# A change to a kernel

A Trainium2 kernel in Tile for eight cores. Each change is traced through the code before it is run; then its result is given, and at the end why.

## The inputs

From the reference program:

~~~python
D_MODEL = 2048
BATCH = 1
SEQ = 256
DEPTH = 1
CHUNK = 64
Q_BLOCK = 128
D_MIX = D_MODEL
M_HEADS = 4
M_DV = D_MIX // 2 // M_HEADS
M_DQK = M_DV // 2
M_QK = 2 * M_HEADS * M_DQK
CONV_W = 4
A_HEADS = 4
A_DV = D_MIX // 2 // A_HEADS
A_DQK = A_DV // 2
D_FF = -(-8 * D_MODEL // (3 * 256)) * 256
RMS_EPS = 1e-6
NEG = -1e30
IN_SIZES = (M_QK, M_HEADS * M_DV, M_HEADS * M_DV, M_HEADS, M_HEADS,
            A_HEADS * 2 * A_DQK, A_HEADS * 2 * A_DQK, A_HEADS * A_DV)
N_IN = sum(IN_SIZES)
kernel_name = 'hymba_mlstm_diffattn_block'
_drawn_inputs = setup_float32
def setup_float32(seed: int = 0) -> dict:
    key = jax.random.key(0)
    ks = jax.random.split(key, 20)
    f32 = jnp.float32
    def nrm(k, shape, scale):
        return jax.random.normal(k, shape, f32) * scale
    return {
        'x': nrm(ks[0], (BATCH, SEQ, D_MODEL), 1.0),
        'norm1_w': 1.0 + nrm(ks[1], (DEPTH, D_MODEL), 0.02),
        'w_in': nrm(ks[2], (DEPTH, D_MODEL, N_IN), D_MODEL ** -0.5),
        'conv_w': nrm(ks[3], (DEPTH, CONV_W, M_QK), CONV_W ** -0.5),
        'conv_b': nrm(ks[4], (DEPTH, M_QK), 0.02),
        'i_bias': nrm(ks[5], (DEPTH, M_HEADS), 0.1),
        'f_bias': jnp.linspace(3.0, 6.0, M_HEADS, dtype=f32)[None, :] + nrm(ks[6], (DEPTH, M_HEADS), 0.1),
        'm_norm_w': 1.0 + nrm(ks[7], (DEPTH, M_HEADS, M_DV), 0.02),
        'q_norm_w': 1.0 + nrm(ks[8], (DEPTH, A_DQK), 0.02),
        'k_norm_w': 1.0 + nrm(ks[9], (DEPTH, A_DQK), 0.02),
        'lambda_q1': nrm(ks[10], (DEPTH, A_DQK), 0.1),
        'lambda_k1': nrm(ks[11], (DEPTH, A_DQK), 0.1),
        'lambda_q2': nrm(ks[12], (DEPTH, A_DQK), 0.1),
        'lambda_k2': nrm(ks[13], (DEPTH, A_DQK), 0.1),
        'a_norm_w': 1.0 + nrm(ks[14], (DEPTH, A_HEADS, A_DV), 0.02),
        'w_out': nrm(ks[15], (DEPTH, D_MIX, D_MODEL), D_MIX ** -0.5),
        'norm2_w': 1.0 + nrm(ks[16], (DEPTH, D_MODEL), 0.02),
        'w_gate': nrm(ks[17], (DEPTH, D_MODEL, D_FF), D_MODEL ** -0.5),
        'w_up': nrm(ks[18], (DEPTH, D_MODEL, D_FF), D_MODEL ** -0.5),
        'w_down': nrm(ks[19], (DEPTH, D_FF, D_MODEL), D_FF ** -0.5),
    }
def setup_float32(seed=0):
    import zlib
    import numpy as np
    out = dict(_drawn_inputs(seed))
    spreads = {}
    factors = {'conv_b': 8.0,
     'i_bias': 8.0,
     'm_norm_w': 8.0,
     'q_norm_w': 4.743,
     'k_norm_w': 4.469,
     'a_norm_w': 5.546,
     'norm2_w': 4.558}
    for name, (base, spread) in spreads.items():
        noise = np.random.default_rng([zlib.crc32(name.encode()), seed]).standard_normal(out[name].shape)
        drawn = base * np.exp(spread * noise) if base else spread * noise
        out[name] = __import__('jax').numpy.asarray(drawn.astype(out[name].dtype))
    for name, factor in factors.items():
        out[name] = (out[name] * factor).astype(out[name].dtype)
    return out
def setup_inputs():
    return {k: jnp.asarray(v).astype(jnp.bfloat16) for k, v in setup_float32(0).items()}
~~~

## The kernel

This version passes the check below. Parts that the changes do not touch are left out, as marked.

~~~python
import math
import numpy as np
import concourse.bass as bass
from concourse import mybir
from concourse.libnrt import (
    PhysicalAddress,
    get_dma_mask_from_physical,
    logical_to_physical_core_id,
)
BF = mybir.dt.bfloat16
F32 = mybir.dt.float32
I32 = mybir.dt.int32
AF = mybir.ActivationFunctionType
ALU = mybir.AluOpType
AX = mybir.AxisListType.X
ET = mybir.EngineType
D = 2048
KT = 16
EPS = 1e-6
NEGBIG = -1e30
LAM_INIT = 0.8 - 0.6 * math.exp(-0.3 * 0)
ALL8 = ("core_a", "core_b", "hbm")
def input_shard_spec():
    return {
        "w_out": (None, None, ALL8),
        "w_gate": (None, None, ALL8),
        "w_up": (None, None, ALL8),
        "w_down": (None, None, ALL8),
        "norm2_w": (None, ALL8),
    }
def _flags():
    t = np.zeros((8, 8), np.float32)
    for r in range(8):
        p, j = r >> 1, r & 1
        t[r, 0] = 1.0 - j
        t[r, 1] = float(j)
        t[r, 2 + p] = 1.0
    return t
def kernel(tc, ins, outs):
    nc = tc.nc
    V, A, P, G, S = nc.vector, nc.scalar, nc.tensor, nc.gpsimd, nc.sync
    pid = nc.partition_id()
    def rng(e, lo, hi):
        return e.with_bounds(min_val=lo, max_val=hi, guaranteed_mod_val=0, out_of_modulus=1)
    pp_, jj = rng(pid >> 1, 0, 3), rng(pid & 1, 0, 1)
    gg, hh = rng(pid >> 2, 0, 1), rng((pid >> 1) & 1, 0, 1)
    import contextlib
    with contextlib.ExitStack() as es:
# ... lines 49 to 51 left out
        def T(shape, dt, name):
            return cp.tile(shape, dt, name=name)
        def W(shape, dt, name, bufs=2):
            return wp.tile(shape, dt, name=name, tag=name, bufs=bufs)
        def PS(name, dt=F32):
            return ps.tile([128, 512 if dt == F32 else 1024], dt, name=name, tag="ps")
        ENG = {ET.PE, ET.Activation, ET.DVE, ET.Pool, ET.SP}
# ... lines 59 to 61 left out
        wA, wC, wB = [cp.tile([128, KT, 256], BF, name=n, tag="w8", bufs=3) for n in ("wA", "wC", "wB")]
# ... lines 63 to 70 left out
        offC = rng((1 - jj) * (2048 + pp_ * 256) + jj * offW, 0, 2816)
        onesb = T([128, 128], BF, "onesb")
        V.memset(onesb[:], 1.0)
        n1r = T([16, 128], BF, "n1r")
        qkr = T([2, 128], BF, "qkr")
        cwr = T([8, 128], BF, "cwr")
        fl = T([128, 8], F32, "fl")
        ifb = T([128, 2, 4], BF, "ifb")
        vec = T([10, 128], BF, "vec")
        cbr = T([1, 256], BF, "cbr")
        flags_d = nc.inline_tensor(_flags(), "flags_tab")
        S.dma_start(out=x_sb[:, 0, 0:1024], in_=xv[:, 0, 0:1024])
        S.dma_start(out=n1r[:], in_=ins["norm1_w"][0].rearrange("(k p) -> k p", p=128))
        S.dma_start(out=x_sb[:, 0, 1024:2048], in_=xv[:, 0, 1024:2048])
        chain = []
        dmy = T([128, 1], F32, "dummy")
        A.activation(dmy[:], onesb[:, 0:1], AF.Sqrt)
        A.dma_start(out=fl[:], in_=flags_d[bass.ds(pid, 1), :].to_broadcast([128, 8]))
        chain.append(A.dma_start(out=wA[:, 0:4, :], in_=win[:, 0:4, bass.ds(offA, 256)]))
        A.dma_start(out=qkr[0:1, :], in_=ins["q_norm_w"][0:1, :])
        A.dma_start(out=qkr[1:2, :], in_=ins["k_norm_w"][0:1, :])
        small = [
            (wG8[:], win[:, :, 3072:3080]),
            (vec[6:7, :], ins["lambda_q1"][0:1, :]),
            (vec[7:8, :], ins["lambda_k1"][0:1, :]),
            (vec[8:9, :], ins["lambda_q2"][0:1, :]),
            (vec[9:10, :], ins["lambda_k2"][0:1, :]),
        ]
        def wdma(out, in_, n_small=0):
            d = S.dma_start(out=out, in_=in_)
            if len(chain) >= 6:
                tc.add_manual_dep(
# ... lines 103 to 112 left out
        for s in range(1, 4):
            wdma(wA[:, 4 * s : 4 * s + 4, :], win[:, 4 * s : 4 * s + 4, bass.ds(offA, 256)], 1 if s == 3 else 0)
        for s in range(4):
            wdma(wC[:, 4 * s : 4 * s + 4, :], win[:, 4 * s : 4 * s + 4, bass.ds(offC, 256)], 1)
# ... lines 117 to 133 left out
        wd = [cp.tile([128, 8, 2, 256], BF, name=f"wd{c}", tag="w8", bufs=3) for c in range(3)]
# ... lines 135 to 143 left out
        G.affine_select(out=id32[:], in_=id32[:], compare_op=ALU.not_equal, fill=1.0, base=0,
                        pattern=[[-1, 128]], channel_multiplier=1)
        idb = T([128, 128], BF, "idb")
# ... lines 147 to 154 left out
        junk = cp.tile([128, D], BF, name="junk", tag="junk", bufs=1)
        vc1 = T([128, 16], F32, "vc1")
        qkc = T([128, 2], F32, "qkc")
        vcb = T([128, 8], F32, "vcb")
        wcol = T([128, 1], F32, "wcol")
        vc = T([128, 10], F32, "vc")
        g2 = vc[:, 0:2]
        dg = T([128, 8, 128], BF, "dg")
        selm, sela, oh = fl[:, 0:1], fl[:, 1:2], fl[:, 2:6]
        xT = [T([128, KT, 128], BF, f"xT{b}") for b in range(2)]
        r1 = T([128, 2], F32, "r1")
        epsr = T([128, 2], F32, "epsr")
        r1b = [T([128, 128], F32, f"r1b{b}") for b in range(2)]
        ct = T([128, 2, 3 + 256], BF, "ct")
# ... lines 169 to 194 left out
        cc = es.enter_context(
            tc.collective(replica_groups=[list(range(8))], shared_outs=shared, sems=18)
        )
        sems = list(cc.sems)
        G.dma_start(out=ifb[:, 0, :], in_=ins["i_bias"][0:1, :].to_broadcast([128, 4]))
        G.dma_start(out=ifb[:, 1, :], in_=ins["f_bias"][0:1, :].to_broadcast([128, 4]))
        G.memset(ones32[:], 1.0)
        G.memset(zero32[:], 0.0)
        G.affine_select(out=tri32[:], in_=ones32[:], compare_op=ALU.is_ge, fill=0.0, base=0,
                        pattern=[[1, 128]], channel_multiplier=-1)
        G.affine_select(out=trim[:], in_=zero32[:, 0:128], compare_op=ALU.is_ge, fill=-NEGBIG, base=0,
                        pattern=[[1, 128]], channel_multiplier=-1)
        def late_loads():
            G.dma_start(out=cbr[:], in_=ins["conv_b"][0:1, bass.ds(offW, 256)])
            G.dma_start(out=vec[0:2, :], in_=ins["norm2_w"][0].rearrange("(k p) -> k p", p=128))
            for i, nm in enumerate(("m_norm_w", "a_norm_w")):
                G.dma_start(out=vec[2 + 2 * i : 4 + 2 * i, :],
                            in_=ins[nm][0, bass.ds(pp_, 1), :].rearrange("o (u p) -> (o u) p", p=128))
        def hm_zero():
            G.memset(hm[0][2][:], 0.0)
            G.memset(hm[1][2][:], 0.0)
        def rsqrt(out, v, n):
            h = W([128, n], F32, f"rs_h{n}")
            t = W([128, n], F32, f"rs_t{n}")
            V.tensor_scalar(out.bitcast(I32), v.bitcast(I32), -0.5, 1597463007.0, ALU.mult, ALU.add)
            V.tensor_scalar(h[:], v, -0.5, None, ALU.mult)
            for _ in range(2):
                for c in range(n):
                    V.scalar_tensor_tensor(t[:, c : c + 1], out[:, c : c + 1], h[:, c : c + 1], out[:, c : c + 1],
                                           ALU.mult, ALU.mult)
                V.scalar_tensor_tensor(out, t[:], 1.5, out, ALU.add, ALU.mult)
        def ag(dst, src, pat="R p f -> S p R f"):
            sem = sems.pop(0)
            inc = cc.remote_dma_broadcast_einops(dst, src, remote_sem=sem, repeat=pat)
            cc.wait_inc(sem, inc, acquire=[dst])
        def send_A(b):
            sem = sems.pop(0)
            for arm in tc.SwitchCoreId([ET.Pool]):
                pd = logical_to_physical_core_id(arm.logical ^ 1, arm.node_id_4, trn_type="TRN2")
                mask = get_dma_mask_from_physical(arm.pa.phys, pd)
                assert bin(mask).count("1") == 16
                cc.remote_dma(rA[b][:], sA[b][:],
                              remote_sem=sem,
                              pid=PhysicalAddress.from_phys(pd).pnc, routing_id=arm.pa.rid, dma_engine_mask=mask)
            cc.wait_inc(sem, 16, acquire=[rA[b][:]])
        def send_C(b):
            sem = sems.pop(0)
            for arm in tc.SwitchCoreId([ET.Pool]):
                lg = arm.logical
                base, i = lg - lg % 4, lg % 4
                for u in range(2):
                    dst = base + 2 * u + (0 if i & 1 else 1)
                    pd = logical_to_physical_core_id(dst, arm.node_id_4, trn_type="TRN2")
                    mask = get_dma_mask_from_physical(arm.pa.phys, pd)
# ... lines 249 to 253 left out
        def warm(n):
            p_ = PS("warm")
            for _ in range(n):
                P.matmul(p_[:, 0:128], onesb[:], onesb[:], start=True, stop=True)
        def n1_cols():
            p_ = PS("pn1", BF)
            P.transpose(p_[:, 0:16], n1r[:], idb[0:16, 0:16])
            V.tensor_copy(vc1[:], p_[:, 0:16])
            V.memset(mrow[:], 0.0)
            V.memset(ct[:, :, 0:3], 0.0)
            V.memset(mrow[:, 0, 0:64], 1.0)
            V.memset(mrow[:, 1, 64:128], NEGBIG)
        def proj_T(b, c, act=False):
            p_ = PS("pxT", BF)
            for i in range(4):
                k = 4 * c + i
                P.transpose(p_[:, i * 128 : i * 128 + 128], x_sb[:, b, k * 128 : k * 128 + 128], idb[:])
            if not act:
                V.tensor_tensor(out=xT[b][:, 4 * c : 4 * c + 4, :],
                                in0=p_[:, 0:512].rearrange("p (k t) -> p k t", k=4),
                                in1=vc1[:, 4 * c : 4 * c + 4].unsqueeze(2).to_broadcast([128, 4, 128]), op=ALU.mult)
            else:
                for i in range(4):
                    A.activation(xT[b][:, 4 * c + i, :], p_[:, i * 128 : i * 128 + 128], AF.Copy,
                                 scale=vc1[:, 4 * c + i : 4 * c + i + 1])
        epst = T([128, 1], F32, "epst")
        V.memset(epst[:], EPS)
        ssxs = [T([128, 2], F32, f"ssx{b}") for b in range(2)]
        def x_sq(b, h):
            A.activation(junk[:, 0:1024], x_sb[:, b, h * 1024 : h * 1024 + 1024], AF.Square,
                         accum_out=ssxs[b][:, h : h + 1])
        def x_fin(b):
            ssx = ssxs[b]
            vx = W([128, 1], F32, "vx")
            V.tensor_tensor(out=vx[:], in0=ssx[:, 0:1], in1=ssx[:, 1:2], op=ALU.add)
            if b == 0:
                sq = W([128, 1], F32, "sqx")
                A.activation(sq[:], vx[:], AF.Sqrt, scale=1.0 / D, bias=epst[:])
                V.tensor_scalar(epsr[:, b : b + 1], vx[:], EPS / D, EPS * EPS, ALU.mult, ALU.add)
                return lambda: V.reciprocal(r1[:, b : b + 1], sq[:])
            else:
                V.tensor_scalar(vx[:], vx[:], 1.0 / D, EPS, ALU.mult, ALU.add)
                V.tensor_scalar(epsr[:, b : b + 1], vx[:], EPS, None, ALU.mult)
                rsqrt(r1[:, b : b + 1], vx[:], 1)
        def gates_mm(b):
            pg = PS("pg")
            for k in range(KT):
                P.matmul(pg[:, 0:2], xT[b][:, k, :], wsel[:, k, :], start=(k == 0), stop=(k == KT - 1))
            return pg
        def r1_diag(b):
            d = W([128, 128], F32, "d1")
            V.tensor_scalar(d[:], id32[:], r1[:, b : b + 1], None, ALU.mult)
            return d
        def r1_rows(b, d):
            p_ = PS("pr1")
            P.matmul(p_[:, 0:128], ones32[:], d[:], start=True, stop=True)
            A.activation(r1b[b][:], p_[:, 0:128], AF.Copy)
        gt = T([128, 2, 2], F32, "gt")
        spt = T([128, 2], F32, "spt")
        pfs = T([128, 2], F32, "pfs")
        ea = T([128, 2, 128], F32, "ea")
        def gates_a(b, pg):
            V.scalar_tensor_tensor(gt[:, b, :], pg[:, 0:2], r1[:, b : b + 1], bif[:], ALU.mult, ALU.add)
            A.activation(spt[:, b : b + 1], gt[:, b, 1:2], AF.Softplus, scale=-1.0)
        def gates_f(b):
            pf = PS("pf")
            P.matmul(pf[:, 0:1], tri32[:], spt[:, b : b + 1], start=True, stop=(b == 0))
            if b == 1:
                P.matmul(pf[:, 0:1], ones32[:], spt[:, 0:1], start=False, stop=True)
            V.tensor_copy(pfs[:, b : b + 1], pf[:, 0:1])
            V.tensor_tensor(out=acol[:, b : b + 1], in0=gt[:, b, 0:1], in1=pf[:, 0:1], op=ALU.add)
        def gates_b(b):
            da = W([128, 128], F32, "da")
            V.tensor_scalar(da[:], id32[:], acol[:, b : b + 1], None, ALU.mult)
            return da
        def gates_c(b, da):
            pa = PS("pa")
            P.matmul(pa[:, 0:128], ones32[:], da[:], start=True, stop=True)
            V.tensor_tensor_scan(out=Mb[:, b, :], data0=zero32[:, 0:128], data1=pa[:, 0:128],
                                 initial=(NEGBIG if b == 0 else Mb[:, 0, 127:128]), op0=ALU.add, op1=ALU.max)
            V.tensor_tensor(out=ea[:, b, :], in0=Mb[:, b, :], in1=trim[:], op=ALU.add)
            A.activation(Et[b][:, b, :], ea[:, b, :], AF.Exp, scale=-1.0, bias=acol[:, b : b + 1])
        def gates_d(b):
            mc = W([128, 1], F32, "mc")
            jk = W([128, 128], F32, "jk")
            V.scalar_tensor_tensor(jk[:], Mb[:, b, :], 1.0, id32[:], ALU.mult, ALU.mult, accum_out=mc[:])
            V.tensor_tensor(out=mc[:], in0=pfs[:, b : b + 1], in1=mc[:], op=ALU.subtract)
            V.tensor_scalar(mc[:], mc[:], 47.0, None, ALU.min)
            A.activation(em[:, b : b + 1], mc[:], AF.Exp)
            if b == 1:
                A.activation(Et[1][:, 0, :], Mb[:, 1, :], AF.Exp, scale=-1.0, bias=acol[:, 0:1])
        wsel = T([128, KT, 2], BF, "wsel")
        bif = T([128, 2], F32, "bif")
        cm = T([128, 1], F32, "cm")
        SC = 128 ** -0.5
        def sel_prep():
            p_ = PS("pqk", BF)
            P.transpose(p_[:, 0:2], qkr[:], idb[0:2, 0:2])
            V.tensor_copy(qkc[:], p_[:, 0:2])
            sm = T([128, 2], F32, "sm")
            V.tensor_scalar(sm[:, 0:1], selm, SC, None, ALU.mult)
            V.tensor_scalar(cm[:], selm, 0.25 * SC, None, ALU.mult)
            V.tensor_scalar(sm[:, 1:2], qkc[:, 1:2], sela, None, ALU.mult)
            V.scalar_tensor_tensor(wcol[:], qkc[:, 0:1], sm[:, 0:1], sm[:, 1:2], ALU.mult, ALU.add)
        def gate_prep():
            tw = T([128, KT * 2, 4], F32, "tw")
            V.tensor_tensor(out=tw[:], in0=wG8[:].rearrange("p k (a h) -> p (k a) h", a=2),
                            in1=oh.unsqueeze(1).to_broadcast([128, KT * 2, 4]), op=ALU.mult)
            with nc.allow_low_precision(reason="one nonzero term"):
                V.tensor_reduce(out=wsel[:].rearrange("p k a -> p (k a)"), in_=tw[:], axis=AX, op=ALU.add)
        def bias_prep():
            tb2 = T([128, 2, 4], F32, "tb2")
            V.tensor_tensor(out=tb2[:], in0=ifb[:], in1=oh.unsqueeze(1).to_broadcast([128, 2, 4]), op=ALU.mult)
            V.tensor_reduce(out=bif[:], in_=tb2[:], axis=AX, op=ALU.add)
        def vec_cols():
            p_ = PS("pv", BF)
            P.transpose(p_[:, 0:10], vec[:], idb[0:10, 0:10])
            V.tensor_copy(vc[:], p_[:, 0:10])
        def conv_diag():
            p_ = PS("pcw", BF)
            P.transpose(p_[:, 0:8], cwr[:], idb[0:8, 0:8])
            V.tensor_copy(vcb[:], p_[:, 0:8])
            for i in range(8):
                A.activation(dg[:, i, :], idb[:], AF.Copy, scale=vcb[:, i : i + 1])
        gcol = T([128, 2, 2], F32, "gcol")
        nlam = T([128, 1], F32, "nlam")
        def lam_prep():
            hs = T([128, 2], F32, "hs")
            V.tensor_scalar(hs[:, 0:1], selm, 0.5, None, ALU.mult)
            V.tensor_scalar(hs[:, 1:2], sela, 1.0 - LAM_INIT, None, ALU.mult)
            V.tensor_scalar(gcol[:, 0, :], vc[:, 2:4], hs[:, 0:1], None, ALU.mult)
            V.scalar_tensor_tensor(gcol[:, 1, :], vc[:, 4:6], hs[:, 1:2], gcol[:, 0, :], ALU.mult, ALU.add)
            lp = T([128, 2], F32, "lp")
            V.tensor_tensor(out=lp[:], in0=vc[:, 6:10:2], in1=vc[:, 7:10:2], op=ALU.mult)
            return lp
        def lam_b(lp):
            pl = PS("pl")
            P.matmul(pl[:, 0:2], ones32[:], lp[:], start=True, stop=True)
            le = T([128, 2], F32, "le")
            A.activation(le[:], pl[:, 0:2], AF.Exp)
            V.tensor_tensor(out=nlam[:], in0=le[:, 1:2], in1=le[:, 0:1], op=ALU.subtract)
            V.tensor_scalar(nlam[:], nlam[:], LAM_INIT, None, ALU.subtract)
        def proj(b, w, name, k0=0, k1=KT, p_=None):
            p_ = p_ or PS(name)
            for k in range(k0, k1):
                P.matmul(p_[:, 0:256], xT[b][:, k, :], w[:, k, :], start=(k == 0), stop=(k == KT - 1))
            return p_
        def A_norm(b, pA, mid=None):
            ssa = W([128, 2], F32, "ssa")
            jk = W([128, 128], BF, "jka")
            for c in range(2):
                A.activation(jk[:], pA[:, c * 128 : c * 128 + 128], AF.Square, accum_out=ssa[:, c : c + 1])
            if mid:
                mid()
            ra = W([128, 2], F32, "ra")
            if b == 0:
                sr = W([128, 2], F32, "sra")
                A.activation(sr[:], ssa[:], AF.Sqrt, scale=1.0 / 128, bias=epsr[:, b : b + 1])
                V.reciprocal(ra[:], sr[:])
            else:
                va = W([128, 2], F32, "va")
                V.tensor_scalar(va[:], ssa[:], 1.0 / 128, epsr[:, b : b + 1], ALU.mult, ALU.add)
                rsqrt(ra[:], va[:], 2)
            an = W([128, 256], F32, "an")
            V.tensor_tensor(out=an[:].rearrange("p (c d) -> p c d", c=2),
                            in0=pA[:, 0:256].rearrange("p (c d) -> p c d", c=2),
                            in1=ra[:].unsqueeze(2).to_broadcast([128, 2, 128]), op=ALU.mult)
            return an
        def A_send(b, an):
            pt = PS("ptA")
            for c in range(2):
                P.transpose(pt[:, c * 128 : c * 128 + 128], an[:, c * 128 : c * 128 + 128], id32[:])
            V.tensor_scalar(sA[b][:].rearrange("p c t -> p (c t)"), pt[:, 0:256], wcol[:], None, ALU.mult)
            send_A(b)
        def C_proj(b, k0=0, k1=KT, p_=None):
            p_ = p_ or [PS("pC"), PS("pC")]
            for k in range(k0, k1):
                for u in range(2):
                    P.matmul(p_[u][:, 0:128], wC[:, k, u * 128 : u * 128 + 128], xT[b][:, k, :],
                             start=(k == 0), stop=(k == KT - 1))
            return p_
        def C_evac(b, p_):
            for u in range(2):
                V.tensor_tensor(out=ct[:, u, 3 + b * 128 : 131 + b * 128], in0=p_[u][:, 0:128], in1=r1b[b][:], op=ALU.mult)
        def C_conv(b, mid=None):
            py = PS("py")
            for u in range(2):
                o = py[:, u * 128 : u * 128 + 128]
                P.matmul(o, cbr[:, u * 128 : u * 128 + 128], onesb[0:1, 0:128], start=True, stop=False)
                for w in range(4):
                    P.matmul(o, dg[:, 4 * u + w, :],
                             ct[:, u, b * 128 + w : b * 128 + w + 128], start=False, stop=(w == 3))
            if mid:
                mid()
            th = W([128, 256], F32, "thc")
            A.activation(th[:], py[:, 0:256], AF.Tanh, scale=0.5)
            V.scalar_tensor_tensor(sC[b][:].rearrange("p u t -> p (u t)"), th[:], 1.0, py[:, 0:256], ALU.add, ALU.mult)
            send_C(b)
        def o_gate(b):
            tg = W([128, 2, 128], BF, "tg")
            A.activation(tg[:], ct[:, :, 3 + b * 128 : 131 + b * 128], AF.Tanh, scale=0.5)
            for u in range(2):
                V.tensor_scalar(wgT[b][:, u, :], tg[:, u, :], gcol[:, 0, u : u + 1], gcol[:, 1, u : u + 1], ALU.mult, ALU.add)
        def B_evac(b, pB):
            A.activation(vt[:, b, :], pB[:, 0:256], AF.Copy, scale=r1[:, b : b + 1])
        def M_qk(b):
            K = 128 * (b + 1)
            nb = b + 1
            pS = PS("pS")
            for c in range(2):
                for s in range(nb):
                    o = pS[:, c * K + s * 128 : c * K + s * 128 + 128]
                    P.matmul(o, rA[b][:, c, :], sA[s][:, c, :], start=True, stop=(s < b))
                    if s == b:
                        P.matmul(o, mrow[:, 0, :], mrow[:, 1, :], start=False, stop=True)
            return pS
        def M_max(b, pS):
            K = 128 * (b + 1)
            mx = W([128, 2], F32, "mx")
            V.tensor_reduce(out=mx[:], in_=pS[:, 0 : 2 * K].rearrange("p (c k) -> p c k", c=2), axis=AX, op=ALU.max,
                            negate=True)
            return mx
        def M_exp(b, pS, mx):
            K = 128 * (b + 1)
            e = W([128, 2, K], BF, f"e{b}", 1)
            rs_ = W([128, 2], F32, "rsum")
            for c in (1, 0):
                A.activation(e[:, c, :], pS[:, c * K : (c + 1) * K], AF.Exp, bias=mx[:, c : c + 1],
                             accum_out=rs_[:, c : c + 1])
            return e, rs_
        def M_pr(b, e, rs_):
            K = 128 * (b + 1)
            co = W([128, 1], F32, "co")
            rc = W([128, 1], F32, "rc")
            V.reciprocal(rc[:], rs_[:, 1:2])
            V.scalar_tensor_tensor(co[:], rs_[:, 0:1], nlam[:], rc[:], ALU.mult, ALU.mult)
            pr = W([128, K], BF, f"pr{b}", 1)
            V.scalar_tensor_tensor(pr[:], e[:, 1, :], co[:], e[:, 0, :], ALU.mult, ALU.add)
            rsa = W([128, 1], F32, "rsa")
            V.tensor_scalar(rsa[:], rs_[:, 0:1], sela, None, ALU.mult)
            return pr, rsa
        def M_w(b):
            K = 128 * (b + 1)
            pM = PS("pM")
            for s in range(b + 1):
                P.matmul(pM[:, s * 128 : s * 128 + 128], rC[s][:, 1, :], rC[b][:, 0, :], start=True, stop=True)
            return pM
        def M_wt(b, pM):
            K = 128 * (b + 1)
            wt = W([128, K], BF, f"wt{b}", 1)
            V.scalar_tensor_tensor(wt[:], pM[:, 0:K], cm[:], Et[b][:].rearrange("p s t -> p (s t)"), ALU.mult, ALU.mult)
            return wt
        def M_blend(b, pr, wt):
            K = 128 * (b + 1)
            pP = PS("pP", BF)
            for s in range(b + 1):
                P.transpose(pP[:, s * 128 : s * 128 + 128], pr[:, s * 128 : s * 128 + 128], idb[:])
            cbm = W([128, K], BF, f"cbm{b}", 1)
            V.scalar_tensor_tensor(cbm[:], pP[:, 0:K], sela, wt[:], ALU.mult, ALU.add)
            return cbm
        def M_pv(b, cbm, rsa, mid=None):
            pO = PS("pO")
            pN = PS("pN")
            for s in range(b + 1):
                P.matmul(pN[:, 0:1], cbm[:, s * 128 : s * 128 + 128], onesb[:, 0:1], start=(s == 0), stop=(s == b))
                P.matmul(pO[:, 0:256], cbm[:, s * 128 : s * 128 + 128], vt[:, s, :], start=(s == 0), stop=(s == b))
            if mid:
                mid()
            jk = W([128, 256], BF, "jkm")
            ssm = W([128, 1], F32, "ssm")
            A.activation(jk[:], pO[:, 0:256], AF.Square, accum_out=ssm[:])
            dn = W([128, 1], F32, "dn")
            V.scalar_tensor_tensor(dn[:], pN[:, 0:1], -1.0, em[:, b : b + 1], ALU.mult, ALU.max)
            V.tensor_tensor(out=dn[:], in0=pN[:, 0:1], in1=dn[:], op=ALU.max)
            V.scalar_tensor_tensor(dn[:], dn[:], selm, rsa[:], ALU.mult, ALU.add)
            e2 = W([128, 1], F32, "e2")
            V.scalar_tensor_tensor(e2[:], dn[:], EPS, dn[:], ALU.mult, ALU.mult)
            vm = W([128, 1], F32, "vm")
            V.scalar_tensor_tensor(vm[:], ssm[:], 1.0 / 256, e2[:], ALU.mult, ALU.add)
            rm = W([128, 1], F32, "rm")
            rsqrt(rm[:], vm[:], 1)
            y = W([128, 256], BF, "y")
            V.tensor_scalar(y[:], pO[:, 0:256], rm[:], None, ALU.mult)
            return y
        def M_send(b, y):
            pY = PS("pY", BF)
            for u in range(2):
                P.transpose(pY[:, u * 128 : u * 128 + 128], y[:, u * 128 : u * 128 + 128], idb[:])
            V.tensor_tensor(out=mixT[b][:].rearrange("p u t -> p (u t)"), in0=pY[:, 0:256],
                            in1=wgT[b][:].rearrange("p u t -> p (u t)"), op=ALU.mult)
            ag(mixall[b][:].rearrange("p r u t -> p r (u t)"), mixT[b][:].rearrange("p u t -> p (u t)"))
        def O_mm(b, u):
            pX = PS("pX")
            P.matmul(pX[:, 0:128], xo[:, b, u * 128 : u * 128 + 128], idb[:], start=True, stop=False)
            for r in range(8):
                for u2 in range(2):
                    kt = (r & 1) * 8 + (r >> 1) * 2 + u2
                    P.matmul(pX[:, 0:128], wo[:, kt, u * 128 : u * 128 + 128], mixall[b][:, r, u2, :], start=False,
                             stop=(r == 7 and u2 == 1))
            return pX
        def O_evac(b, u, pX, sq):
            if u == 0:
                sq = W([128, 2, 128], BF, "sq")
            A.activation(sq[:, u, :], pX[:, 0:128], AF.Square)
            V.tensor_scalar(x1m[b][:, 64 * u : 64 * u + 64].bitcast(BF), pX[:, 0:128], g2[:, u : u + 1], None, ALU.mult)
            return sq
        def O_send(b, pXs, sq):
            pq = PS("pq")
            for u in range(2):
                P.matmul(pq[:, 0:1], sq[:, u, :], onesb[:, 0:1], start=(u == 0), stop=(u == 1))
            V.tensor_copy(x1m[b][:, 128:129], pq[:, 0:1])
            ag(x1all[b][:], x1m[b][:])
            x1t = W([128, 256], BF, "x1t")
            for u in range(2):
                A.activation(x1t[:, u * 128 : u * 128 + 128], pXs[u][:, 0:128], AF.Copy)
            return x1t
        def out_proj(b):
            p0 = O_mm(b, 0)
            sq = O_evac(b, 0, p0, None)
            p1 = O_mm(b, 1)
            O_evac(b, 1, p1, sq)
            return [p0, p1], sq
        def out_res(b, x1t):
            pR = PS("pR", BF)
            for u in range(2):
                P.transpose(pR[:, u * 128 : u * 128 + 128], x1t[:, u * 128 : u * 128 + 128], idb[:])
            A.activation(x1r[b][:], pR[:, 0:256], AF.Copy)
        def norm2(b):
            s2 = W([128, 1], F32, "s2")
            V.tensor_reduce(out=s2[:], in_=x1all[b][:, :, 128:129].rearrange("p r o -> p (r o)"),
                            axis=AX, op=ALU.add)
            V.tensor_scalar(s2[:], s2[:], 1.0 / D, EPS, ALU.mult, ALU.add)
            r2 = W([128, 1], F32, "r2")
            rsqrt(r2[:], s2[:], 1)
            V.tensor_scalar(r2h[b][:], r2[:], 0.5, None, ALU.mult)
            d2 = W([128, 128], F32, "d2")
            V.tensor_scalar(d2[:], id32[:], r2[:], None, ALU.mult)
            return d2
        def norm2_rows(b, d2):
            p2 = PS("p2")
            P.matmul(p2[:, 0:128], ones32[:], d2[:], start=True, stop=True)
            A.activation(r2b[b][:], p2[:, 0:128], AF.Copy)
        wl = cp.tile([128, KT, 128], BF, name="wl", tag="junk", bufs=1)
        def wl_prep():
            for i in range(2):
                V.tensor_copy(wl[:, :, 64 * i : 64 * i + 64], wgu[:, :, i, 640:704])
        def ffn_chunk(b, c, hooks=(), kouter=False):
            hooks = list(hooks)
            def hook():
                if hooks:
                    h = hooks.pop(0)
                    if h:
                        h()
            if kouter:
# ... lines 608 to 619 left out
                for t in range(2):
                    V.tensor_tensor(out=tg[:, t, :], in0=pk[t][:, 0:128], in1=r2b[b][:], op=ALU.mult)
                A.activation(th[:], tg[:], AF.Tanh, scale=0.5)
                V.scalar_tensor_tensor(th[:], th[:], 1.0, tg[:], ALU.add, ALU.mult)
                for t in range(2):
                    V.tensor_tensor(out=hm[b][c][:, t, :], in0=th[:, t, :], in1=pk[2 + t][:, 0:128], op=ALU.mult)
                ag(hall[b][c][:].rearrange("p r a t -> p r (a t)"), hm[b][c][:].rearrange("p a t -> p (a t)"))
                return
            pg = PS("pG")
            if c < 2:
# ... lines 630 to 644 left out
            else:
# ... lines 646 to 652 left out
                ul = W([64, 128], F32, "ul")
                A.activation(ul[:], pg[64:128, 256:384], AF.Copy)
                tg = W([128, 2, 128], F32, "ftg")
                V.tensor_tensor(out=tg[:, 0, :], in0=pg[:, 0:128], in1=r2b[b][:], op=ALU.mult)
                V.tensor_tensor(out=tg[0:64, 1, :], in0=pg[0:64, 256:384], in1=r2b[b][0:64, :], op=ALU.mult)
                th = W([128, 2, 128], F32, "fth")
                A.activation(th[:, 0, :], tg[:, 0, :], AF.Tanh, scale=0.5)
                A.activation(th[0:64, 1, :], tg[0:64, 1, :], AF.Tanh, scale=0.5)
                V.scalar_tensor_tensor(th[:, 0, :], th[:, 0, :], 1.0, tg[:, 0, :], ALU.add, ALU.mult)
                V.scalar_tensor_tensor(th[0:64, 1, :], th[0:64, 1, :], 1.0, tg[0:64, 1, :], ALU.add, ALU.mult)
                V.tensor_tensor(out=hm[b][2][:, 0, :], in0=th[:, 0, :], in1=pg[:, 128:256], op=ALU.mult)
                V.tensor_tensor(out=hm[b][2][0:64, 1, :], in0=th[0:64, 1, :], in1=ul[:], op=ALU.mult)
            ag(hall[b][c][:].rearrange("p r a t -> p r (a t)"), hm[b][c][:].rearrange("p a t -> p (a t)"))
        def down(b):
            pD = PS("pD")
            n = 0
            for c in range(3):
                for t in range(2):
                    ft = 2 * c + t
                    kk = 64 if ft == 5 else 128
                    for r in range(8):
                        P.matmul(pD[:, 0:256], hall[b][c][0:kk, r, t, :], wd[c][0:kk, r, t, :], start=(n == 0), stop=(n == 47))
                        n += 1
            V.scalar_tensor_tensor(om[b][:], pD[:, 0:256], r2h[b][:], x1r[b][:], ALU.mult, ALU.add)
            A.activation(oall[b][:, 0, :], om[b][:], AF.Copy)
            gather(b)
            S.dma_start(out=outs[0][0, b * 128 : b * 128 + 128, :].rearrange("p (r c) -> p r c", r=8), in_=oall[b][:])
        def gather(b):
            sem = sems.pop(0)
            total = 3 * 16 + 4 * 8
            for arm in tc.SwitchCoreId([ET.Pool]):
                r = arm.logical % 8
                if r == 0:
                    cc.wait_inc(sem, total, acquire=[oall[b][:]])
                else:
                    pd = logical_to_physical_core_id(arm.logical - r, arm.node_id_4, trn_type="TRN2")
                    mask = get_dma_mask_from_physical(arm.pa.phys, pd)
                    assert bin(mask).count("1") == (16 if r < 4 else 8)
                    cc.remote_dma(oall[b][:, r, :], om[b][:], remote_sem=sem,
                                  pid=PhysicalAddress.from_phys(pd).pnc, routing_id=arm.pa.rid,
                                  dma_engine_mask=mask)
        st = {}
        late_loads()
        warm(24)
        n1_cols()
        proj_T(0, 0)
        proj_T(0, 1)
        proj_T(0, 2)
        x_sq(0, 0)
        x_sq(0, 1)
        fin0 = x_fin(0)
        proj_T(0, 3)
        fin0()
        d10 = r1_diag(0)
        pA0 = proj(0, wA, "pA", 0, 8)
        conv_diag()
        proj(0, wA, "pA", 8, 12, pA0)
        sel_prep()
        r1_rows(0, d10)
        proj(0, wA, "pA", 12, 16, pA0)
        bias_prep()
        an0 = A_norm(0, pA0)
        gate_prep()
        pC0 = C_proj(0, 0, 4)
        A_send(0, an0)
        pg0 = gates_mm(0)
        C_proj(0, 4, 8, pC0)
        gates_a(0, pg0)
        C_proj(0, 8, 12, pC0)
        gates_f(0)
        da0 = gates_b(0)
        vec_cols()
        lp = lam_prep()
        gates_c(0, da0)
        lam_b(lp)
        C_proj(0, 12, 16, pC0)
        C_evac(0, pC0)
        C_conv(0, lambda: (proj_T(1, 0), x_sq(1, 0)))
        gates_d(0)
        proj_T(1, 1)
        pS0 = M_qk(0)
        o_gate(0)
        mx0 = M_max(0, pS0)
        es0 = M_exp(0, pS0, mx0)
        pB0 = proj(0, wB, "pB", 0, 8)
        pA1 = proj(1, wA, "pA", 0, 8)
        pr0, rsa0 = M_pr(0, *es0)
        proj(0, wB, "pB", 8, 16, pB0)
        B_evac(0, pB0)
        pM0 = M_w(0)
        wt0 = M_wt(0, pM0)
        cb0 = M_blend(0, pr0, wt0)
        pC1 = C_proj(1, 0, 3)
        y0 = M_pv(0, cb0, rsa0)
        C_proj(1, 3, 8, pC1)
        proj_T(1, 2, act=True)
        x_sq(1, 1)
        proj_T(1, 3, act=True)
        C_proj(1, 8, 12, pC1)
        proj(1, wA, "pA", 8, 12, pA1)
        M_send(0, y0)
        x_fin(1)
        d11 = r1_diag(1)
        proj(1, wA, "pA", 12, 16, pA1)
        pg1 = gates_mm(1)
        C_proj(1, 12, 16, pC1)
        an1 = A_norm(1, pA1, lambda: r1_rows(1, d11))
        gates_a(1, pg1)
        C_evac(1, pC1)
        A_send(1, an1)
        gates_f(1)
        C_conv(1)
        da1 = gates_b(1)
        gates_c(1, da1)
        pX0, sq0 = out_proj(0)
        pB1 = proj(1, wB, "pB", 0, 4)
        x1t0 = O_send(0, pX0, sq0)
        gates_d(1)
        proj(1, wB, "pB", 4, 16, pB1)
        B_evac(1, pB1)
        o_gate(1)
        pS1 = M_qk(1)
        mx1 = M_max(1, pS1)
        es1 = M_exp(1, pS1, mx1)
        pr1, rsa1 = M_pr(1, *es1)
        pM1 = M_w(1)
        wt1 = M_wt(1, pM1)
# ... lines 780 to 783 left out
        def h_pv1():
            st["y1"] = M_pv(1, cb1, rsa1)
            st["d20"] = norm2(0)
        def h_send1():
            M_send(1, st["y1"])
        def h_rows0():
            norm2_rows(0, st["d20"])
        def h_osend1():
            st["x1t1"] = O_send(1, *st["o1"])
        def h_ores1():
            out_res(1, st["x1t1"])
        ffn_chunk(0, 0, [h_pv1, None, h_send1, h_rows0])
        wl_prep()
        ffn_chunk(0, 1, kouter=True)
        st["o1"] = out_proj(1)
        ffn_chunk(0, 2, [h_osend1, None, h_ores1])
        d21 = norm2(1)
        ffn_chunk(1, 0, [None, lambda: norm2_rows(1, d21)])
        ffn_chunk(1, 1)
        ffn_chunk(1, 2)
# ... lines 804 to 806 left out
~~~

## The check

Each version is built for the chip and then run in the instruction-level simulator with its race detector on. The run must end, and the outputs must be finite and agree with the reference within bounds. A version can fail by a data race, a semaphore race, a deadlock, NaN or inf, wrong values, a read of memory that it has not written, or a refusal by the build. The simulator fills memory that was never written with NaN and refuses most reads of bytes that still belong to an earlier tile. Tile gives a tile its slot at its first write; tiles of one tag take their slots in the order in which the code first writes them, while other ready work may be reordered; a deadlock over slots is found when the kernel is built. The race detector takes semaphore waits and drains, with what follows from them, as order. Queue order serves between TensorE's matmuls and transposes, except in the row-tile case below; on another engine it does not order a compute instruction's write after an earlier compute instruction's read, whatever the distance. It also counts as data races, when nothing orders them, two engines on one PSUM bank and 32-partition quadrant, reads included; two matmuls from different row tiles of one tiling mode into one bank and quadrant; and two Pool instructions in which different Q7 cores both read or both write the same 16 partitions, the cores being counted from each operand's start partition. A wait on an engine's compute instruction covers its earlier compute instructions. Most reads of SBUF or PSUM bytes last written under another tensor's name are refused, padding included.

## Change 1, to the kernel above

~~~diff
--- before.py
+++ after.py
@@ -84,7 +84,7 @@
         S.dma_start(out=x_sb[:, 0, 1024:2048], in_=xv[:, 0, 1024:2048])
         chain = []
         dmy = T([128, 1], F32, "dummy")
-        A.activation(dmy[:], onesb[:, 0:1], AF.Sqrt)
+        A.activation(dmy[:], onesb[:, 0:1], AF.Softplus)
         A.dma_start(out=fl[:], in_=flags_d[bass.ds(pid, 1), :].to_broadcast([128, 8]))
         chain.append(A.dma_start(out=wA[:, 0:4, :], in_=win[:, 0:4, bass.ds(offA, 256)]))
         A.dma_start(out=qkr[0:1, :], in_=ins["q_norm_w"][0:1, :])
@@ -213,16 +213,8 @@
         def hm_zero():
             G.memset(hm[0][2][:], 0.0)
             G.memset(hm[1][2][:], 0.0)
-        def rsqrt(out, v, n):
-            h = W([128, n], F32, f"rs_h{n}")
-            t = W([128, n], F32, f"rs_t{n}")
-            V.tensor_scalar(out.bitcast(I32), v.bitcast(I32), -0.5, 1597463007.0, ALU.mult, ALU.add)
-            V.tensor_scalar(h[:], v, -0.5, None, ALU.mult)
-            for _ in range(2):
-                for c in range(n):
-                    V.scalar_tensor_tensor(t[:, c : c + 1], out[:, c : c + 1], h[:, c : c + 1], out[:, c : c + 1],
-                                           ALU.mult, ALU.mult)
-                V.scalar_tensor_tensor(out, t[:], 1.5, out, ALU.add, ALU.mult)
+        def rsqrt(out, v, eps):
+            G.tensor_scalar(out, v, eps, -0.5, ALU.add, ALU.pow)
         def ag(dst, src, pat="R p f -> S p R f"):
             sem = sems.pop(0)
             inc = cc.remote_dma_broadcast_einops(dst, src, remote_sem=sem, repeat=pat)
@@ -276,25 +268,16 @@
                 for i in range(4):
                     A.activation(xT[b][:, 4 * c + i, :], p_[:, i * 128 : i * 128 + 128], AF.Copy,
                                  scale=vc1[:, 4 * c + i : 4 * c + i + 1])
-        epst = T([128, 1], F32, "epst")
-        V.memset(epst[:], EPS)
         ssxs = [T([128, 2], F32, f"ssx{b}") for b in range(2)]
         def x_sq(b, h):
             A.activation(junk[:, 0:1024], x_sb[:, b, h * 1024 : h * 1024 + 1024], AF.Square,
-                         accum_out=ssxs[b][:, h : h + 1])
+                         scale=D**-0.5, accum_out=ssxs[b][:, h : h + 1])
         def x_fin(b):
             ssx = ssxs[b]
             vx = W([128, 1], F32, "vx")
             V.tensor_tensor(out=vx[:], in0=ssx[:, 0:1], in1=ssx[:, 1:2], op=ALU.add)
-            if b == 0:
-                sq = W([128, 1], F32, "sqx")
-                A.activation(sq[:], vx[:], AF.Sqrt, scale=1.0 / D, bias=epst[:])
-                V.tensor_scalar(epsr[:, b : b + 1], vx[:], EPS / D, EPS * EPS, ALU.mult, ALU.add)
-                return lambda: V.reciprocal(r1[:, b : b + 1], sq[:])
-            else:
-                V.tensor_scalar(vx[:], vx[:], 1.0 / D, EPS, ALU.mult, ALU.add)
-                V.tensor_scalar(epsr[:, b : b + 1], vx[:], EPS, None, ALU.mult)
-                rsqrt(r1[:, b : b + 1], vx[:], 1)
+            rsqrt(r1[:, b : b + 1], vx[:], EPS)
+            V.tensor_scalar(epsr[:, b : b + 1], vx[:], EPS, EPS * EPS, ALU.mult, ALU.add)
         def gates_mm(b):
             pg = PS("pg")
             for k in range(KT):
@@ -373,8 +356,9 @@
             p_ = PS("pcw", BF)
             P.transpose(p_[:, 0:8], cwr[:], idb[0:8, 0:8])
             V.tensor_copy(vcb[:], p_[:, 0:8])
-            for i in range(8):
-                A.activation(dg[:, i, :], idb[:], AF.Copy, scale=vcb[:, i : i + 1])
+        def conv_dg(i0, i1):
+            for i in range(i0, i1):
+                V.tensor_scalar(dg[:, i, :], idb[:], vcb[:, i : i + 1], None, ALU.mult)
         gcol = T([128, 2, 2], F32, "gcol")
         nlam = T([128, 1], F32, "nlam")
         def lam_prep():
@@ -402,18 +386,12 @@
             ssa = W([128, 2], F32, "ssa")
             jk = W([128, 128], BF, "jka")
             for c in range(2):
-                A.activation(jk[:], pA[:, c * 128 : c * 128 + 128], AF.Square, accum_out=ssa[:, c : c + 1])
+                A.activation(jk[:], pA[:, c * 128 : c * 128 + 128], AF.Square, scale=128**-0.5,
+                             accum_out=ssa[:, c : c + 1])
             if mid:
                 mid()
             ra = W([128, 2], F32, "ra")
-            if b == 0:
-                sr = W([128, 2], F32, "sra")
-                A.activation(sr[:], ssa[:], AF.Sqrt, scale=1.0 / 128, bias=epsr[:, b : b + 1])
-                V.reciprocal(ra[:], sr[:])
-            else:
-                va = W([128, 2], F32, "va")
-                V.tensor_scalar(va[:], ssa[:], 1.0 / 128, epsr[:, b : b + 1], ALU.mult, ALU.add)
-                rsqrt(ra[:], va[:], 2)
+            rsqrt(ra[:], ssa[:], epsr[:, b : b + 1])
             an = W([128, 256], F32, "an")
             V.tensor_tensor(out=an[:].rearrange("p (c d) -> p c d", c=2),
                             in0=pA[:, 0:256].rearrange("p (c d) -> p c d", c=2),
@@ -521,17 +499,15 @@
                 mid()
             jk = W([128, 256], BF, "jkm")
             ssm = W([128, 1], F32, "ssm")
-            A.activation(jk[:], pO[:, 0:256], AF.Square, accum_out=ssm[:])
+            A.activation(jk[:], pO[:, 0:256], AF.Square, scale=1.0 / 16, accum_out=ssm[:])
             dn = W([128, 1], F32, "dn")
             V.scalar_tensor_tensor(dn[:], pN[:, 0:1], -1.0, em[:, b : b + 1], ALU.mult, ALU.max)
             V.tensor_tensor(out=dn[:], in0=pN[:, 0:1], in1=dn[:], op=ALU.max)
             V.scalar_tensor_tensor(dn[:], dn[:], selm, rsa[:], ALU.mult, ALU.add)
             e2 = W([128, 1], F32, "e2")
             V.scalar_tensor_tensor(e2[:], dn[:], EPS, dn[:], ALU.mult, ALU.mult)
-            vm = W([128, 1], F32, "vm")
-            V.scalar_tensor_tensor(vm[:], ssm[:], 1.0 / 256, e2[:], ALU.mult, ALU.add)
             rm = W([128, 1], F32, "rm")
-            rsqrt(rm[:], vm[:], 1)
+            rsqrt(rm[:], ssm[:], e2[:])
             y = W([128, 256], BF, "y")
             V.tensor_scalar(y[:], pO[:, 0:256], rm[:], None, ALU.mult)
             return y
@@ -554,7 +530,7 @@
         def O_evac(b, u, pX, sq):
             if u == 0:
                 sq = W([128, 2, 128], BF, "sq")
-            A.activation(sq[:, u, :], pX[:, 0:128], AF.Square)
+            A.activation(sq[:, u, :], pX[:, 0:128], AF.Square, scale=D**-0.5)
             V.tensor_scalar(x1m[b][:, 64 * u : 64 * u + 64].bitcast(BF), pX[:, 0:128], g2[:, u : u + 1], None, ALU.mult)
             return sq
         def O_send(b, pXs, sq):
@@ -582,9 +558,8 @@
             s2 = W([128, 1], F32, "s2")
             V.tensor_reduce(out=s2[:], in_=x1all[b][:, :, 128:129].rearrange("p r o -> p (r o)"),
                             axis=AX, op=ALU.add)
-            V.tensor_scalar(s2[:], s2[:], 1.0 / D, EPS, ALU.mult, ALU.add)
             r2 = W([128, 1], F32, "r2")
-            rsqrt(r2[:], s2[:], 1)
+            rsqrt(r2[:], s2[:], EPS)
             V.tensor_scalar(r2h[b][:], r2[:], 0.5, None, ALU.mult)
             d2 = W([128, 128], F32, "d2")
             V.tensor_scalar(d2[:], id32[:], r2[:], None, ALU.mult)
@@ -692,7 +667,6 @@
                                   pid=PhysicalAddress.from_phys(pd).pnc, routing_id=arm.pa.rid,
                                   dma_engine_mask=mask)
         st = {}
-        late_loads()
         warm(24)
         n1_cols()
         proj_T(0, 0)
@@ -700,43 +674,47 @@
         proj_T(0, 2)
         x_sq(0, 0)
         x_sq(0, 1)
-        fin0 = x_fin(0)
+        x_fin(0)
+        late_loads()
         proj_T(0, 3)
-        fin0()
         d10 = r1_diag(0)
         pA0 = proj(0, wA, "pA", 0, 8)
         conv_diag()
+        sel_prep()
         proj(0, wA, "pA", 8, 12, pA0)
-        sel_prep()
         r1_rows(0, d10)
+        conv_dg(0, 4)
         proj(0, wA, "pA", 12, 16, pA0)
+        an0 = A_norm(0, pA0)
+        conv_dg(4, 6)
+        pC0 = C_proj(0, 0, 2)
+        A_send(0, an0)
+        C_proj(0, 2, 4, pC0)
+        gate_prep()
         bias_prep()
-        an0 = A_norm(0, pA0)
-        gate_prep()
-        pC0 = C_proj(0, 0, 4)
-        A_send(0, an0)
         pg0 = gates_mm(0)
         C_proj(0, 4, 8, pC0)
         gates_a(0, pg0)
-        C_proj(0, 8, 12, pC0)
+        conv_dg(6, 8)
         gates_f(0)
         da0 = gates_b(0)
         vec_cols()
+        C_proj(0, 8, 12, pC0)
+        gates_c(0, da0)
         lp = lam_prep()
-        gates_c(0, da0)
         lam_b(lp)
         C_proj(0, 12, 16, pC0)
         C_evac(0, pC0)
-        C_conv(0, lambda: (proj_T(1, 0), x_sq(1, 0)))
-        gates_d(0)
+        C_conv(0, lambda: gates_d(0))
+        pS0 = M_qk(0)
+        mx0 = M_max(0, pS0)
+        proj_T(1, 0)
         proj_T(1, 1)
-        pS0 = M_qk(0)
+        es0 = M_exp(0, pS0, mx0)
         o_gate(0)
-        mx0 = M_max(0, pS0)
-        es0 = M_exp(0, pS0, mx0)
+        pr0, rsa0 = M_pr(0, *es0)
         pB0 = proj(0, wB, "pB", 0, 8)
         pA1 = proj(1, wA, "pA", 0, 8)
-        pr0, rsa0 = M_pr(0, *es0)
         proj(0, wB, "pB", 8, 16, pB0)
         B_evac(0, pB0)
         pM0 = M_w(0)
@@ -745,19 +723,20 @@
         pC1 = C_proj(1, 0, 3)
         y0 = M_pv(0, cb0, rsa0)
         C_proj(1, 3, 8, pC1)
+        x_sq(1, 0)
         proj_T(1, 2, act=True)
         x_sq(1, 1)
-        proj_T(1, 3, act=True)
+        x_fin(1)
         C_proj(1, 8, 12, pC1)
+        M_send(0, y0)
+        proj_T(1, 3)
         proj(1, wA, "pA", 8, 12, pA1)
-        M_send(0, y0)
-        x_fin(1)
         d11 = r1_diag(1)
         proj(1, wA, "pA", 12, 16, pA1)
         pg1 = gates_mm(1)
-        C_proj(1, 12, 16, pC1)
         an1 = A_norm(1, pA1, lambda: r1_rows(1, d11))
         gates_a(1, pg1)
+        C_proj(1, 12, 16, pC1)
         C_evac(1, pC1)
         A_send(1, an1)
         gates_f(1)
~~~

### Trace

1. The hunks in order.
   - `dmy` activation: Sqrt becomes Softplus.
   - `rsqrt(out, v, eps)`: one Pool `tensor_scalar` (add, pow -0.5). Tags `rs_h*` and `rs_t*` go.
   - `epst` removed. `x_sq` gains `scale=D**-0.5`. `x_fin` computes r1 on Pool and epsr on VectorE for both b.
   - `conv_diag` split; the new `conv_dg` writes `dg` on VectorE.
   - `A_norm`: Square scale 128**-0.5, then one rsqrt with pointer epsr. Tags `sra`, `va` go.
   - `M_pv`: scale 1/16, rsqrt with e2. Tag `vm` goes.
   - `O_evac`: scale D**-0.5. `norm2` loses its scaling line.
   - Main order: `late_loads` later; sel_prep, gate_prep, bias_prep, conv_dg, gates_d, proj_T(1,*), x_sq(1,*), x_fin(1), o_gate, M_pr, M_send(0) and C_proj pieces moved.

2. Dummy activation. `dmy` is not read in the printed lines. Softplus of 1.0 is finite, and Softplus is already used in `gates_a`. `onesb` is memset before it. Closed.

3. Does Pool touch PSUM in the new rsqrt? The Trainium skill's PSUM page says GpSimd can never access PSUM. The calls are `(r1, vx, EPS)`, `(ra, ssa, epsr)`, `(rm, ssm, e2)`, `(r2, s2, EPS)`. All of these come from `T(...)` or `W(...)`; PSUM tiles come only from `PS`. In `norm2`, s2 is reduced from `x1all`, a collective destination, into a W tile. Every operand is fp32, and epsr and e2 are [128,1] per-partition scalars. Whether pow is legal on Pool the Trainium skill does not say; nothing printed contradicts it.

4. Is the arithmetic equal?
   - x: each half sums (x·2048^-0.5)², so vx is the mean. r1 = (vx+1e-6)^-0.5, as before. epsr = EPS·vx + EPS², against the old vx·EPS/D + EPS² with an unscaled vx. For b=1 the old value was (mean+EPS)·EPS, the same.
   - A_norm: ssa is the mean over 128, and (ssa+epsr)^-0.5 matches the old form. The call covers two columns with one scalar per partition, which fits since both share epsr.
   - M_pv: (1/16)² = 1/256. dn²·EPS is still added.
   - O_evac: each square carries 1/2048 before bf16 rounding, whose relative error does not change. The core sums pass through `x1m[:,128:129]` and the eight are added in `norm2`, so s2 is the mean; EPS is then added inside the pow.
   - Arguments to pow are sums of squares plus a nonnegative term. x and projected rows are nonzero, so no zero base arises.
   Values close.

5. Pool neighbours. The new instructions start at partition 0 and span 128 partitions, so core k always serves partitions 16k to 16k+15 of every operand. The GPSIMD page's stale-read warning concerns partitions written by a different core; here inputs come from VectorE or ScalarE and outputs go to VectorE or ScalarE, under Tile's semaphores. No core mismatch.

6. Can a Pool wait block a needed rsqrt for ever? `gather` puts `cc.wait_inc` inside a Pool switch, so waits may sit on Pool. Code order on each core: rsqrt r1(0), rsqrt ra(0), send_A(0), send_C(0), rsqrt rm(0), rsqrt r1(1), M_send(0), rsqrt ra(1), send_A(1), send_C(1), O_send(0), rsqrt rm(1), rsqrt r2(0), M_send(1). Each wait needs a peer's send issued at the same program point, whose producers need only earlier points. For instance rm(0) follows the C wait, and `M_w(0)` needs rC[0] anyway; r2(0) needs x1all[0], from the O_send before it. Sem pops keep A0, C0, mix0, A1, C1, so each core pairs the same semaphore. No cycle in the printed order.

7. `late_loads` after `x_fin(0)`. Its DMAs write `cbr` and `vec[0:6]`. First readers are `C_conv(0)` and `vec_cols`, both later. `vec[6:10]` comes from `small`. r1(0), now ahead on Pool, needs only x and ssx, so the queue does not circle.

8. Moved producers.
   - wcol and cm: sel_prep precedes A_send(0) and M_wt(0).
   - wsel: gate_prep precedes gates_mm(0). bif: bias_prep precedes gates_a(0).
   - vcb is copied in conv_diag; dg 0-3, 4-5, 6-7 are all written before C_conv(0) reads `dg[:, 4*u+w, :]`, index 7 at most.
   - r1: x_fin(0) precedes r1_diag(0). r1b[0] precedes C_evac(0).
   - gates_d(0) as `mid` reads Mb and pfs from gates_c(0) and gates_f(0); em is read in M_pv(0).
   - gcol and nlam precede o_gate(0) and M_pr(0).

9. xT ranges. C_proj(0) pieces are 0-2, 2-4, 4-8, 8-12, 12-16, with start at k=0 and stop at k=15 once each. For block 1, proj_T(1,0) and (1,1) fill k 0-7 before proj(1,wA,0,8) and C_proj(1,0,8). proj_T(1,2) fills 8-11 before C_proj(1,8,12). proj_T(1,3) fills 12-15 before proj(1,wA,12,16), gates_mm(1) and C_proj(1,12,16). x_sq(1,0) and (1,1) precede x_fin(1). `junk` is last written there, before wl_prep takes the slot. Closed.

10. Does the new order exhaust tag "ps"? The pool's bufs line is left out; a 2 KiB tile is a bank, so eight at most. Early: pA0, pcw, pqk, pr1 drain without needing later tiles. While pC0's two are live, ptA, pg, pf, pv, pa, pl each come and go: at most eight even before most are read, and none of their readers needs a later-allocated tile except along the serial gate chain. At `M_send(0)`, pA1, two pC1, pO, pN, pxT(1,2), pY make at most seven; pO and pN are released once y exists, which pY itself needs. Then pxT(1,3), pg1, pr1 join pA1 and pC1 for at most six held. A_norm's `mid` allocates pr1 while pA1 is live; pr1 is evacuated by ScalarE without waiting for pA1 to be released. C_conv's `mid` now allocates nothing. No slot cycle appears.

11. Removed waits and names. The `fin0` lambda and `sqx` go together with their callers. `epst` has no remaining printed use. `proj_T(1,3)` now uses the VectorE branch with vc1, already written. Fresh W tags shrink in total, so space is not at risk. VectorE `conv_dg` has one tensor input plus a pointer scalar, all starting at partition 0.

12. Weighing: no certain fault was found. The riskiest new access is Pool's pow reading ssa and epsr with a pointer scalar; it is closed by both being SBUF fp32 tiles written earlier (`rsqrt(ra[:], ssa[:], epsr[:, b : b + 1])`). Residual doubt lies in Pool accepting pow and in the left-out slot counts. The forecast is a pass.

Verdict before the run: it passes the check (chance of passing: 82 in 100).

### Result

The version was refused by the build.

~~~text
AssertionError: tensor_scalar on nc.gpsimd: op0=add and op1=pow must each be one of bypass, add, subtract, mult, max, min, is_equal, is_gt, is_ge, is_le, is_lt, the Pool engine's TENSOR_SCALAR op set (neuron-cc: NCC_IXCG966 "Instruction engine check failed (Pool)"; a bit-vector op pair is a Vector-engine-only form there, NCC_IBIR766). not_equal and the bit-vector ops run on nc.vector.tensor_scalar; divide, pow, mod and abs_max on neither engine's tensor_scalar
~~~

## Trying a fix

The build refuses a `tensor_scalar` on `nc.gpsimd` with op0=add and op1=pow, because Pool's listed set has add but not pow. The line is `G.tensor_scalar(out, v, eps, -0.5, ALU.add, ALU.pow)` in the new `rsqrt`, first reached from `x_fin(0)`. All its callers, `x_fin`, `A_norm`, `M_pv` and `norm2`, share it. Moving the same pair to VectorE is no cure: the message also excludes pow and divide from that engine's `tensor_scalar`. A repair has to form (v + eps)^-0.5 from accepted operations for one or two columns, with an immediate or a per-partition `eps`. The body of `rsqrt` is the one place that serves every caller; the former VectorE bit estimate and two Newton steps supply it, preceded by the add, while the scaled squares and the new order stay.

~~~diff
--- before.py
+++ after.py
@@ -215,5 +215,16 @@
             G.memset(hm[1][2][:], 0.0)
         def rsqrt(out, v, eps):
-            G.tensor_scalar(out, v, eps, -0.5, ALU.add, ALU.pow)
+            n = out.shape[1]
+            a = W([128, n], F32, f"rs_a{n}")
+            h = W([128, n], F32, f"rs_h{n}")
+            t = W([128, n], F32, f"rs_t{n}")
+            V.tensor_scalar(a[:], v, eps, None, ALU.add)
+            V.tensor_scalar(out.bitcast(I32), a[:].bitcast(I32), -0.5, 1597463007.0, ALU.mult, ALU.add)
+            V.tensor_scalar(h[:], a[:], -0.5, None, ALU.mult)
+            for _ in range(2):
+                for c in range(n):
+                    V.scalar_tensor_tensor(t[:, c : c + 1], out[:, c : c + 1], h[:, c : c + 1], out[:, c : c + 1],
+                                           ALU.mult, ALU.mult)
+                V.scalar_tensor_tensor(out, t[:], 1.5, out, ALU.add, ALU.mult)
         def ag(dst, src, pat="R p f -> S p R f"):
             sem = sems.pop(0)
~~~

No pow is left, and the estimate and Newton steps are the forms that passed before the change, now fed v + eps. `out.shape[1]` is 1 or 2 at every call. Six small tags come back or arrive while `epst`, `sqx`, `sra`, `va` and `vm` stay gone, so space should hold. The build stopped early, so the new order has not been tested: a slot cycle in tag "ps" could still show. The traced lifetimes give none, which leaves a pass likely. Chance of passing: 85 in 100.

The patched version passed the check.

The passing run confirms that the Newton body is accepted and keeps outputs within bounds in the new order; the patched version was not run on a chip. The patch cures the fault for the check. It gives up the single Pool instruction: every inverse root is now on VectorE, also `r1` and `ra` of block 0, which had used a Sqrt activation and `V.reciprocal`. The scaled squares, the removed Sqrt activations and the new order stay. No other printed line uses pow.

## Why change 1 failed

What decides the case is the pairing of engine, instruction form and ALU op: each op of a fused `tensor_scalar` has to be in the set that the engine takes for that form. The rule comes from the build's message. Before the change every inverse root was built from a bit estimate with Newton steps or from a Sqrt activation with `V.reciprocal`, so the question never arose. Schedule, values and dtypes play no part.

On a chip. The build refuses this version, so no program exists and nothing reaches a chip.

The trace in hindsight. Step 3 reached the faulty line and let it through with "nothing printed contradicts it". The absence of a contradiction was treated as permission: memory, dtype and the shape of the scalar operand were checked, the op pair against the engine and the instruction form was not. Step 12 named the same access as the riskiest and closed it by "both being SBUF fp32 tiles", which has no bearing on pow, though it kept Pool's acceptance of pow as residual doubt.

The printed code gave a warning rather than proof: the passing kernel uses pow in no printed line.

Step 6 is wrong to suggest that the waits may sit on Pool: `cc.wait_inc` by default only declares a count and holds no engine, inside a switch arm too. Step 10 argues from at most eight slots although the line giving `bufs` is left out, so its reasoning rests on an assumption; the patched version, whose order is the same, did build without a slot deadlock.

To carry over. When a change fuses arithmetic into one instruction, on the same engine or another, check each ALU op against the set which that engine accepts for that instruction form; legal memory and dtypes do not settle it, and an op that no passing line uses needs evidence of its own.
